# A change to a kernel

A Trainium2 kernel in raw Bass. Each change is traced through the code before it is run; then its result is given, and at the end why.

## The inputs

From the reference program:

~~~python
D_MODEL = 1024
BATCH = 1
SEQ = 256
DEPTH = 2
N_MIXERS = 4
D_FF = 2816
N_MOD = 9
EPS = 1e-6
Q_BLOCK = 128
GRID_W = 64
POOL_WINDOWS = (2, 4, 8, 16)
N_POOL = len(POOL_WINDOWS)
POOL_GROUP = D_MODEL // N_POOL
DIFF_HEADS = 8
DIFF_HEAD_DIM = D_MODEL // DIFF_HEADS // 2
DIFF_V_DIM = 2 * DIFF_HEAD_DIM
ROPE_THETA = 500000.0
ROT_DIM = DIFF_HEAD_DIM // 4
GQA_HEADS = 8
GQA_KV_HEADS = 2
GQA_HEAD_DIM = D_MODEL // GQA_HEADS
GQA_GROUP = GQA_HEADS // GQA_KV_HEADS
GQA_Q_DIM = GQA_HEADS * GQA_HEAD_DIM
GQA_KV_DIM = GQA_KV_HEADS * GQA_HEAD_DIM
AXIAL_THETA = 10000.0
AXIAL_DIM = GQA_HEAD_DIM // 2
CONV_WIDTH = 3
DEPTH_2 = 1
A_HEADS = 8
A_HEAD_DIM = 64
A_WIDTH = A_HEADS * A_HEAD_DIM
MOBA_BLOCK = 256
MOBA_TOPK = 3
MOBA_QCHUNK = 32
ROPE_THETA_2 = 10000.0
B_HEADS = 4
B_HEAD_DIM = 128
B_WIDTH = B_HEADS * B_HEAD_DIM
MLSTM_CHUNK = 64
CONV_WIDTH_2 = 4
D_FF_2 = ((8 * D_MODEL + 3 * 256 - 1) // (3 * 256)) * 256
NORM_EPS = 1e-6
IN_WIDTH = sum(IN_SIZES)
def setup_inputs(seed=0):
    out = dict(first_inputs(seed))
    for name, value in second_inputs(seed + 1).items():
        if name != "x":
            out[name + "_2"] = value
    return out
def setup_inputs(seed=0):
    import zlib
    import numpy as np
    out = dict(_drawn_inputs(seed))
    spreads = {}
    factors = {'norm_mix_g_2': 5.071,
     'b_igate_2': 200.0,
     'mlstm_norm_g_2': 23.625,
     'norm_ffn_g_2': 11.063,
     'norm_final_g_2': 21.585}
    for name, (base, spread) in spreads.items():
        noise = np.random.default_rng([zlib.crc32(name.encode()), seed]).standard_normal(out[name].shape)
        drawn = base * np.exp(spread * noise) if base else spread * noise
        out[name] = __import__('jax').numpy.asarray(drawn.astype(out[name].dtype))
    for name, factor in factors.items():
        out[name] = (out[name] * factor).astype(out[name].dtype)
    return out
~~~

## The kernel

This version passes the check below. Parts that the changes do not touch are left out, as marked.

~~~python
import math
from collections import namedtuple
from contextlib import ExitStack
import numpy as np
import concourse.bass as bass
from concourse import mybir
F32 = mybir.dt.float32
F32R = mybir.dt.float32r
ALU = mybir.AluOpType
ACT = mybir.ActivationFunctionType
AX = mybir.AxisListType
P = 128
D = 1024
S = 256
TB = S // P
KT = D // P
# ... lines 17 to 19 left out
BLK = 512
# ... lines 21 to 24 left out
NMOD = 9
MCH = 512
A, B, T, M = 4, 5, 6, 7
# ... lines 28 to 36 left out
class Nth:
    def __init__(self, first, i=None, per=0):
        self.first, self.i, self.per = first, i, per
        self.at = first if i is None else i * per + first
    def back(self, k):
        return self.first - k if self.i is None else self.i * self.per + (self.first - k)
    def lap(self, size):
# ... lines 44 to 48 left out
    def next(self, name):
        n = self.n.get(name, 0)
        self.n[name] = n + 1
        if self.i is None:
            return Nth(n)
        return Nth(n, self.i, self.per[name])
    def seen(self, name):
        n = self.n.get(name, 0)
        return n if self.i is None else self.i * self.per[name] + n
# ... lines 58 to 98 left out
def build(nc, d, out):
    ctx = ExitStack()
    def sb(name, cols, dt=F32, parts=P):
        return ctx.enter_context(nc.sbuf_tensor(name, [parts, cols], dt))
    def sem(name):
        return ctx.enter_context(nc.semaphore(name))
    with ctx:
        ps = ctx.enter_context(nc.psum_tensor("ps", [P, 8, BLK], F32))
# ... lines 107 to 116 left out
        arena = sb("arena", 9984)
        ident = sb("ident", P)
        ones = sb("ones", P)
        cols = sb("cols", 104)
        modb = sb("modb", 2 * NMOD * KT)
        modc = sb("modc", 2 * NMOD * KT)
        scol = sb("scol", KT)
# ... lines 124 to 129 stand in the diff
        xnt = xn[:, :].rearrange("p (t n) -> p t n", t=TB)
        nth = nthi[:, :].rearrange("p (k s) -> p k s", k=KT)
        ntl = ntlo[:, :].rearrange("p (k s) -> p k s", k=KT)
        hth = hthi[:, :].rearrange("p (b k s) -> p b k s", b=2, k=2)
        htl = htlo[:, :].rearrange("p (b k s) -> p b k s", b=2, k=2)
        C_NORM, C_C, C_MIX, C_FFN, C_CONV = 0, 48, 56, 64, 72
# ... lines 136 to 142 left out
        class Arena:
            def __init__(self):
                self.at = 0
            def take(self, n, parts=P):
                self.at += n
                assert self.at <= 9984, self.at
                return arena[0:parts, self.at - n:self.at]
# ... lines 150 to 155 stand in the diff
        row = arena[:, 9984 - D:9984]
        ar = Arena()
        ar.at = 4 * MCH * 2 + MCH + TB * FFW
        padded = ar.take(2 * (S + 16)).rearrange("p (k s) -> p k s", k=2)
        win = [ar.take(2 * (S + 16)).rearrange("p (k s) -> p k s", k=2) for _ in range(2)]
# ... lines 161 to 182 left out
        ar.at = rest
# ... lines 184 to 186 left out
        ar.at = rest
# ... lines 188 to 201 left out
        raw_landed = [sem(f"raw_landed{i}") for i in range(RAW)]
        w_hi, w_lo, w_used = sem("w_hi"), sem("w_lo"), sem("w_used")
        filled = {b: sem(f"filled{b}") for b in (A, B, T, M)}
        drained = {b: sem(f"drained{b}") for b in (A, B, T, M)}
        sums_done = sem("sums_done")
        sums_read = [sem("sums_read0"), sem("sums_read1")]
        silu_done = sem("silu_done")
# ... lines 209 to 220 stand in the diff
            sem("row_landed"), sem("edge_landed"), sem("attn_landed"), sem("mix_landed"), sem("late_landed"))
        consts_set, cact_ready = sem("consts_set"), sem("cact_ready")
        out_done, y_ready = sem("out_done"), sem("y_ready")
        dve_chain, pool_chain, act_chain = sem("dve_chain"), sem("pool_chain"), sem("act_chain")
        pool_diff, pool_hi, pool_lo = sem("pool_diff"), sem("pool_hi"), sem("pool_lo")
        lam_prod, lam_exp = sem("lam_prod"), sem("lam_exp")
        roped = sem("roped")
        top_ready, probs_ready, mix_ready, head_out, out_copied = (
            sem("top_ready"), sem("probs_ready"), sem("mix_ready"), sem("head_out"), sem("out_copied"))
        heads_v, heads_rstd, heads_normed = sem("heads_v"), sem("heads_rstd"), sem("heads_normed")
        conv_in, conv_sum, conv_out, conv_done = sem("conv_in"), sem("conv_sum"), sem("conv_out"), sem("conv_done")
        gated = sem("gated")
        mask_landed, attention_over = sem("mask_landed"), sem("attention_over")
        rows_step, rows_act, rows_done = sem("rows_step"), sem("rows_act"), sem("rows_done")
        hb_ready, den_abs = sem("hb_ready"), sem("den_abs")
        den_ready, decay_in, decay_out = sem("den_ready"), sem("decay_in"), sem("decay_out")
        y_done, merged = sem("y_done"), sem("merged")
        def kn(w, k0, k, c0, n):
            return w.rearrange("(k p) n -> p k n", p=P)[:, k0:k0 + k, c0:c0 + n]
        ffns = [(d["ffn_w_gu"][0, 0], d["ffn_w_down"][0, 0]), (d["ffn_w_gu"][0, 1], d["ffn_w_down"][0, 1]),
# ... lines 241 to 248 stand in the diff
        pool_pieces = [(d["pool_w"].rearrange("g (k p) n -> p (g k) n", p=P), 8)]
        qkv_pieces = pieces_of_matrix(d["diff_w_qkv"], range(0, 3 * D, BLK))
        wo_pieces = pieces_of_matrix(d["diff_w_o"], (0, BLK))
# ... lines 252 to 263 left out
        class Chain:
            def __init__(self, eng, s):
                self.eng, self.s, self.n = eng, s, 0
            def link(self, ins):
                ins.then_inc(self.s, 1)
                self.n += 1
            def wait(self):
                self.eng.wait_ge(self.s, self.n)
# ... lines 272 to 274 left out
        def _(sp):
            n = Tally()
            def free_slot(p):
                if p.i is not None or p.first >= RAW:
                    sp.wait_ge(w_hi, p.back(RAW - 2))
                    sp.wait_ge(w_lo, p.back(RAW - 2))
                s = p.first % RAW
                return raw[:, s * PIECE:(s + 1) * PIECE], raw_landed[s]
            def load_gu(w, j, k0):
                dst, landed = free_slot(n.next("piece"))
                dst = dst.rearrange("p (k g n) -> p k g n", k=4, g=2)
                src = w.rearrange("(k p) (g n) -> p k g n", p=P, g=2)
                for g in range(2):
                    sp.dma_start(dst[:, :, g, :], src[:, k0:k0 + 4, g, bass.ds(j * FFW, FFW)]).then_inc(landed, 16)
            def load_down(w, j):
                dst, landed = free_slot(n.next("piece"))
                dst = dst.rearrange("p (k n) -> p k n", k=2)
                src = w.rearrange("(j k p) n -> p k j n", p=P, k=2)
# ... lines 293 to 295 left out
            def ffn(f):
                gu, down = ffns[f]
# ... lines 298 to 306 left out
                load_down(down, STEPS - 1)
            def matrix(pieces):
                for src, k in pieces:
                    dst, landed = free_slot(n.next("piece"))
                    dst = dst.rearrange("p (k n) -> p k n", k=k)
# ... lines 312 to 317 stand in the diff
            sp.dma_start(prow[64:72, :], d["norm_ffn_g_2"].rearrange("a (k p) -> (a k) p", p=P)).then_inc(prm_landed, 16)
            sp.dma_start(prow[72:104, :], d["conv_w_2"].rearrange("a j (k p) -> (a j k) p", p=P)).then_inc(prm_landed, 16)
            for l in range(2):
                sp.dma_start(brow[l], d["mod_b"][l, :].rearrange("(k p) -> k p", p=P)).then_inc(prm_landed, 16)
            sp.dma_start(ident[:, :], d["ident"]).then_inc(ident_landed, 16)
            sp.dma_start(x, d["x"][0].rearrange("(t p) n -> p t n", p=P)).then_inc(x_landed, 16)
# ... lines 324 to 335 left out
            for t in range(TB):
                sp.wait_ge(y_ready, t + 1)
                sp.dma_start(out[0, t * P:(t + 1) * P, :], xnt[:, t, :]).then_inc(out_done, 16)
            sp.wait_ge(out_done, 16 * TB)
        @block.tensor
        def _(pe):
            n = Tally()
            def piece():
                p = n.next("piece")
                pe.wait_ge(w_lo, p.back(-2))
                s = p.first % RING
                return whi[:, s * PIECE:(s + 1) * PIECE], wlo[:, s * PIECE:(s + 1) * PIECE]
            def bank(b):
                f = n.next(b)
                if f.first:
                    pe.wait_ge(drained[b], f.at)
                return ps[:, b, :]
            def three(o, hi, lo, wh, wl, start, stop):
                pe.matmul(o, hi, wh, start=start, stop=False)
                pe.matmul(o, hi, wl, start=False, stop=False)
                return pe.matmul(o, lo, wh, start=False, stop=stop)
            def turned(t, h, first):
                pe.wait_ge(nt_lo, 4 * first + 2 * t + h + 1)
            def columns(kt, first):
                o = [None, None]
                for h in range(kt // 4):
                    wh, wl = piece()
                    wh = wh.rearrange("p (k n) -> p k n", k=4)
                    wl = wl.rearrange("p (k n) -> p k n", k=4)
                    for t in range(TB):
                        if h == 0:
                            o[t] = bank((A, B)[t])
                        if first is not None:
                            turned(t, h, first)
                        for k in range(4):
                            kk = 4 * h + k
                            mm = three(o[t], nth[:, kk, t * P:(t + 1) * P], ntl[:, kk, t * P:(t + 1) * P],
                                       wh[:, k, :], wl[:, k, :], kk == 0, kk == kt - 1)
                        if t == 0 and h == kt // 4 - 1:
                            mm.then_inc(filled[A], 1)
                    mm.then_inc(w_used, 1)
# ... lines 377 to 379 left out
            def down(par, start, stop, s=None):
                wh, wl = piece()
                wh = wh.rearrange("p (k h n) -> p k h n", k=2, h=2)
                wl = wl.rearrange("p (k h n) -> p k h n", k=2, h=2)
                for t in range(TB):
                    if start:
                        sums_free(t, s)
                    for h in range(2):
                        for k in range(2):
                            mm = three(ps[:, 2 * t + h, :], hth[:, par, k, t * P:(t + 1) * P],
                                       htl[:, par, k, t * P:(t + 1) * P], wh[:, k, h, :], wl[:, k, h, :],
                                       start and k == 0, stop and k == 1)
# ... lines 392 to 397 stand in the diff
                o = bank(T)
                for k in range(2):
                    for t in range(TB):
                        mm = pe.transpose(o[:, (2 * k + t) * P:(2 * k + t + 1) * P],
                                          sil[:, t, k * P:(k + 1) * P], ident[:, :])
                mm.then_inc(filled[T], 1)
            def sum_chunk():
                c = n.next("chunk")
                pe.wait_ge(acc_step, c.at * KT + KT)
                o = bank(M)
# ... lines 408 to 413 stand in the diff
                for h, b in enumerate((M, T)):
                    pe.matmul(bank(b), ones[:, :], xn[:, h * BLK:(h + 1) * BLK], start=True, stop=True)\
                      .then_inc(filled[b], 1)
# ... lines 417 to 440 stand in the diff
                step(1, True)
                if MOD_LOOP[f][2][0]:
                    sum_chunk()
                with pe.Fori(0, (STEPS - 3) // 2) as i:
                    n.enter(i, pe_turn(f))
                    for e in range(2):
                        step(e, False)
# ... lines 448 to 454 stand in the diff
                    gate_rows()
# ... lines 456 to 466 stand in the diff
                wl = wl.rearrange("p (k n) -> p k n", k=KT)
                s = n.next("sums").at
                for t in range(TB):
# ... lines 470 to 476 left out
                    if t == 0:
                        mm.then_inc(sums_done, 1)
                mm.then_inc(w_used, 1)
            def onto_sums(halves, first, k0=0):
                s = n.next("sums").at
                for c in range(2):
                    for h in range(halves):
                        wh, wl = piece()
                        wh = wh.rearrange("p (k n) -> p k n", k=4)
                        wl = wl.rearrange("p (k n) -> p k n", k=4)
                        for t in range(TB):
# ... lines 488 to 490 left out
                            for k in range(4):
                                kk = k0 + 4 * h + k
                                mm = three(ps[:, 2 * t + c, :], nth[:, kk, t * P:(t + 1) * P],
                                           ntl[:, kk, t * P:(t + 1) * P], wh[:, k, :], wl[:, k, :],
                                           h == 0 and k == 0, h == halves - 1 and k == 3)
                            if c == 1 and h == halves - 1 and t == 0:
                                mm.then_inc(sums_done, 1)
# ... lines 498 to 504 stand in the diff
                pe.wait_ge(drained[B], n.seen(B))
                def scores(h):
                    o = bank(T)
                    for i, c0 in enumerate((0, D)):
# ... lines 509 to 511 left out
                    mm.then_inc(filled[T], 1)
                    pe.wait_ge(drained[T], n.seen(T))
                    for c, b in enumerate((A, B)):
# ... lines 515 to 519 left out
                        mm.then_inc(filled[b], 1)
                def mix(h):
# ... lines 522 to 527 left out
                    mm.then_inc(filled[M], 1)
# ... lines 529 to 548 left out
            def second_mix():
                first = n.next("turned").at
                pe.wait_ge(mix_landed, 16 * 4)
                o = bank(M)
                for t in range(TB):
                    for k in range(KT):
# ... lines 555 to 561 stand in the diff
                    pe.wait_ge(conv_in, 2 * b + 2)
                    for t in range(TB):
                        o = bank((T, M)[t])
                        for q in range(4):
                            mm = pe.transpose(o[:, q * P:(q + 1) * P], convin[:, t, q * P:(q + 1) * P], ident[:, :])
                        mm.then_inc(filled[(T, M)[t]], 1)
# ... lines 568 to 571 left out
                for r in range(HA // 2):
# ... lines 573 to 577 left out
                    mm.then_inc(filled[T], 1)
                    pe.wait_ge(drained[T], n.seen(T))
                    for e in range(2):
# ... lines 581 to 584 left out
                        pe.matmul(o[:, P:3 * P], qkTa[rows, P:S], qkTa[rows, S:2 * S], start=True, stop=True)\
                          .then_inc(filled[A], 1)
# ... lines 587 to 590 left out
                        mm.then_inc(filled[M], 1)
# ... lines 592 to 614 left out
                for h in range(HB):
# ... lines 616 to 626 left out
                    pe.matmul(o[:, 129:258], scT[:, S:S + P], vbx[:, 1, h, :], start=False, stop=True)\
                      .then_inc(filled[B], 1)
# ... lines 629 to 632 left out
                first = n.next("turned").at
# ... lines 634 to 641 left out
            def for_b(first):
                wh, wl = piece()
                wh = wh.rearrange("p (k n) -> p k n", k=4)
                wl = wl.rearrange("p (k n) -> p k n", k=4)
                for t in range(TB):
# ... lines 647 to 651 left out
                    if t == 0:
                        mm.then_inc(filled[A], 1)
                mm.then_inc(w_used, 1)
            pe.sem_inc(w_used, 1)
            pe.wait_ge(prm_landed, 16 * 7)
            pe.wait_ge(ident_landed, 16)
            o = bank(A)
            pe.transpose(o[:, 0:NROWS], prow[0:NROWS, :], ident[0:NROWS, 0:NROWS])
# ... lines 660 to 667 stand in the diff
            pool()
            turn_join()
            ffn(1, True)
# ... lines 671 to 681 left out
        def _(act):
            n = Tally()
            own = Chain(act, act_chain)
            def make_hi():
                p = n.next("piece")
                act.wait_ge(raw_landed[p.first % RAW], p.lap(RAW) * 32 + 32)
                if p.i is not None or p.first >= RING:
                    act.wait_ge(w_used, p.back(RING - 2))
# ... lines 690 to 692 left out
            def split(k):
                for _ in range(k):
                    make_hi()
            def full(b):
                f = n.next(b)
                act.wait_ge(filled[b], (n.next("small B") if b == B else f).at + 1)
                return ps[:, b, :]
# ... lines 700 to 715 left out
            def step(par, k, ahead=3):
                steps(None, k, ahead)
                inner_hi(par)
# ... lines 719 to 731 left out
            def join(split_too=True, squared=1):
                n.next("join")
                for t in range(TB):
                    for _ in range(squared):
                        squares(t)
                    for h in range(2):
# ... lines 738 to 741 left out
                        if split_too:
                            act.wait_ge(drained[b], f.at + 1)
                            nc.scalar.activation(nth[:, 4 * h:4 * h + 4, t * P:(t + 1) * P],
                                                 xnt[:, t, h * BLK:(h + 1) * BLK].rearrange("p (k s) -> p k s", k=4),
                                                 ACT.Copy).then_inc(nt_hi, 1)
            def turned_hi():
                for t in range(TB):
                    for h in range(2):
                        o = full(((A, B), (T, M))[t][h])
                        nc.scalar.activation(nth[:, 4 * h:4 * h + 4, t * P:(t + 1) * P],
                                             o.rearrange("p (k s) -> p k s", k=4), ACT.Copy).then_inc(nt_hi, 1)
            def skip_chunks(k):
                for _ in range(k):
                    n.next(M)
# ... lines 756 to 770 left out
                    gate_rows(0.5)
            def pool():
                for g in range(4):
# ... lines 774 to 779 stand in the diff
                for b in range(6):
                    split(2)
                    f = n.next(A)
                    act.wait_ge(filled[A], f.at + 1)
# ... lines 784 to 822 left out
            def second_mix():
# ... lines 824 to 874 left out
                act.wait_ge(filled[T], n.seen(T))
                own.link(nc.scalar.activation(va_rows[0], ps[0:4, T, S:2 * S], ACT.Abs))
                own.wait()
                own.link(nc.scalar.activation(va_rows[0], va_rows[0], ACT.Exp, scale=-1.0))
                own.wait()
# ... lines 880 to 902 left out
                for c in range(2):
                    n.next(A)
                    n.next(B)
                    split(1)
# ... lines 907 to 914 stand in the diff
            join()
            ffn(0, True)
            join(False)
# ... lines 918 to 933 left out
        def _(dve):
# ... lines 935 to 944 left out
            def split(k):
                for _ in range(k):
                    make_lo()
            def full(b):
                f = n.next(b)
                dve.wait_ge(filled[b], (n.next("small B") if b == B else f).at + 1)
                return ps[:, b, :]
            def full_with_piece(b, pieces_behind):
                n.next(b)
                dve.wait_ge(w_used, n.seen("piece") - (pieces_behind - 1))
                return ps[:, b, :]
            def add_chunk():
                c = n.next("chunk")
                for k in range(KT):
                    if k % 4 == 0:
                        dve.wait_ge(mod_landed[k // 4], c.at * 16 + 16)
                    src = mraw[k // 4][:, k % 4, :]
                    if k == 0:
                        e = v.tensor_scalar(acc, src, cact[:, 0:1], None, ALU.mult)
                    else:
                        dve.wait_ge(acc_step, c.at * KT + k)
                        e = v.scalar_tensor_tensor(acc, src, cact[:, k:k + 1], acc, ALU.mult, ALU.add)
                    e.then_inc(acc_step, 1)
            def keep_chunk(at):
# ... lines 969 to 974 stand in the diff
                for t, b in enumerate((A, B)):
                    if t == 0:
                        f = n.next(A)
# ... lines 978 to 984 left out
            def inner_lo(par):
                f = n.next(T)
                dve.wait_ge(ht_hi, n.next("inner").at + 1)
                at = slice(par * BLK, (par + 1) * BLK)
                v.tensor_tensor(htlo[:, at], ps[:, T, :], hthi[:, at].bitcast(F32), ALU.subtract)\
# ... lines 990 to 999 stand in the diff
                turns = (STEPS - 1) // 2 - (f == 4)
                with dve.Fori(0, turns) as i:
                    n.enter(i, {"piece": 6, A: 2, B: 2, T: 2, "silu": 4, "inner": 2,
                                **({M: per, "chunk": per} if per else {})})
# ... lines 1004 to 1024 left out
            def joined(t, gated, by_piece):
                s = n.next("sums 0") if t == 0 else n.next("sums 1")
                if t == 0:
                    dve.wait_ge(sums_done, s.at + 1)
                else:
                    dve.wait_ge(w_used, n.seen("piece") - (by_piece - 1))
                o = ps[:, 2 * t:2 * t + 2, :].rearrange("p b n -> p (b n)")
                if gated:
# ... lines 1033 to 1035 left out
                    v.tensor_tensor(xnt[:, t, :], o, gate[:, :], ALU.mult).then_inc(sums_read[t], 1)
# ... lines 1037 to 1039 left out
                else:
                    v.tensor_tensor(x[:, t, :], x[:, t, :], o, ALU.add).then_inc(sums_read[t], 1)
                    dve.wait_ge(sums_read[t], s.at + 1)
            def join(g_cols, shift=None, scale=None, sums=True, gated=True, by_piece=2, split_too=True,
                     final=False):
                if scale is not None:
                    own.link(v.scalar_tensor_tensor(scol[:, :], scale, 1.0, g_cols, ALU.add, ALU.mult))
                    own.wait()
                    g_cols = scol[:, :]
                for t in range(TB):
                    if sums:
                        joined(t, gated, by_piece)
                        if gated:
                            own.wait()
# ... lines 1054 to 1057 left out
                    if final:
                        r, nx = n.next("rstd"), n.next("x")
                        if t == 0:
                            dve.wait_ge(row_landed, 32)
                        dve.wait_ge(rstd_done, r.at + 1)
# ... lines 1063 to 1071 stand in the diff
                        for q in range(4):
                            k = 4 * h + q
                            e = v.tensor_scalar(xnt[:, t, k * P:(k + 1) * P], o[:, q * P:(q + 1) * P],
                                                g_cols[:, k:k + 1], None if shift is None else shift[:, k:k + 1],
                                                ALU.mult, *(() if shift is None else (ALU.add,)))
                        e.then_inc(drained[b], 1)
                    if split_too:
                        for h in range(2):
                            dve.wait_ge(nt_hi, n.next("turned half").at + 1)
                            at = nth[:, 4 * h:4 * h + 4, t * P:(t + 1) * P]
                            v.tensor_tensor(ntl[:, 4 * h:4 * h + 4, t * P:(t + 1) * P],
                                            xnt[:, t, h * BLK:(h + 1) * BLK].rearrange("p (k s) -> p k s", k=4),
                                            at.bitcast(F32), ALU.subtract).then_inc(nt_lo, 1)
            def turned_lo():
                for t in range(TB):
                    for h in range(2):
# ... lines 1088 to 1091 left out
                        dve.wait_ge(nt_hi, n.next("turned half").at + 1)
                        v.tensor_tensor(ntl[:, 4 * h:4 * h + 4, t * P:(t + 1) * P],
                                        ps[:, b, :].rearrange("p (k s) -> p k s", k=4),
                                        nth[:, 4 * h:4 * h + 4, t * P:(t + 1) * P].bitcast(F32), ALU.subtract)\
                         .then_inc(nt_lo, 1)
                        v.engine_nop().then_inc(drained[b], 1)
            def pool():
# ... lines 1099 to 1101 left out
                for g, w in enumerate(WINDOWS):
                    own.wait()
# ... lines 1104 to 1106 left out
                    own.wait()
                    src, lo, hi = padded, 1, S + 16
                    own.link(v.tensor_tensor(win[0][:, :, 1:hi], src[:, :, 0:hi - 1], src[:, :, 1:hi], ALU.add))
                    for j in range(1, g + 1):
                        m = 1 << (j - 1)
                        src, dst = win[(j - 1) % 2], win[j % 2]
                        lo, hi = lo + m, hi - m
                        own.wait()
                        own.link(v.tensor_tensor(dst[:, :, lo:hi], src[:, :, lo - m:hi - m], src[:, :, lo + m:hi + m],
                                                 ALU.add))
                    own.wait()
# ... lines 1118 to 1124 left out
                    own.wait()
                    diff = win[(g + 1) % 2][:, :, 8:8 + S]
                    v.scalar_tensor_tensor(diff, o[:, :, 8:8 + S], 1.0 / w, padded[:, :, 8:8 + S],
                                           ALU.mult, ALU.subtract).then_inc(pool_diff, 1)
                    dve.wait_ge(pool_hi, g + 1)
# ... lines 1130 to 1135 stand in the diff
                dve.wait_ge(drained[M], n.seen(M))
                dve.wait_ge(drained[T], n.seen(T))
                dve.wait_ge(row_landed, 16)
                own.link(v.tensor_tensor(gate[:, :], gate[:, :], row, ALU.mult))
                own.wait()
            def diff_attention():
# ... lines 1142 to 1150 left out
                own.wait()
# ... lines 1152 to 1155 left out
                own.wait()
                own.link(v.tensor_scalar(lam[:, 5:6], lam[:, 4:5], LAM_INIT, None, ALU.subtract))
                own.wait()
# ... lines 1159 to 1195 left out
            def second_mix():
# ... lines 1197 to 1208 left out
                for b in range(2):
# ... lines 1210 to 1220 left out
                    for q in range(4):
# ... lines 1222 to 1228 left out
                        for j in range(4):
                            tap = cols[:, C_CONV + 8 * j + k:C_CONV + 8 * j + k + 1]
                            src = pad[:, j:j + S]
# ... lines 1232 to 1344 left out
                for t in range(TB):
                    s = n.next("sums 0") if t == 0 else n.next("sums 1")
                    if t == 0:
                        dve.wait_ge(sums_done, s.at + 1)
                    else:
                        dve.wait_ge(w_used, n.seen("piece") - 1)
# ... lines 1351 to 1354 left out
                for c in range(2):
# ... lines 1356 to 1364 left out
                    own.wait()
# ... lines 1366 to 1368 left out
                own.wait()
# ... lines 1370 to 1372 left out
                split(4)
            v.engine_nop().then_inc(w_lo, 1)
            o = full(A)
            v.tensor_copy(cols[:, :], o[:, 0:NROWS]).then_inc(cols_copied, 1)
# ... lines 1377 to 1387 stand in the diff
            join(*modulated(0, 0), sums=False)
            ffn(0, True)
            join(*modulated(0, 1), split_too=False)
# ... lines 1391 to 1403 left out
            for t in range(TB):
# ... lines 1405 to 1410 left out
                dve.wait_ge(rstd_done, r.at + 1)
# ... lines 1412 to 1414 left out
        def _(pool):
# ... lines 1416 to 1418 left out
            def load_chunk(layer, chunk):
                c = n.next("chunk")
                src = d["mod_w"][layer].rearrange("(k p) n -> p k n", p=P)
                for h in range(2):
                    if c.first:
# ... lines 1424 to 1429 stand in the diff
                layer, first, pat = MOD_LOOP[f]
                per = sum(pat)
                if per:
                    with pool.Fori(0, (STEPS - 1) // 2) as i:
                        n.enter(i, {"chunk": per})
                        for k in range(per):
                            load_chunk(layer, i * per + (first + k))
                        n.leave((STEPS - 1) // 2)
            def diagonals(layer, v):
# ... lines 1439 to 1445 stand in the diff
                        pool.wait_ge(sq_done, r + 1)
                        g.tensor_scalar(ss[:, t:t + 1], ss[:, t:t + 1], 1.0 / D, EPS, ALU.mult, ALU.add)\
                         .then_inc(rstd_v, 1)
# ... lines 1449 to 1454 stand in the diff
                own.link(g.tensor_scalar(hss[:, 0:k], hss[:, 0:k], 1.0 / width, EPS, ALU.mult, ALU.add))
                own.wait()
                g.tensor_tensor(hss[:, 0:k], hss[:, 0:k], power[:, 0:1].to_broadcast([P, k]), ALU.pow)\
                 .then_inc(heads_rstd, 1)
            def rope(x1, x2, cos, sin, tmp):
                own.wait()
# ... lines 1461 to 1464 left out
                own.wait()
                g.tensor_tensor(x1, tmp[0], tmp[1], ALU.subtract)
                own.link(g.tensor_tensor(x2, tmp[2], tmp[3], ALU.add))
            def skip(k=1, **kw):
                for name, b in (("a", A), ("b", B), ("t", T), ("m", M)):
                    n.n[b] = n.n.get(b, 0) + kw.get(name, 0) * k
# ... lines 1471 to 1476 left out
            def diag_of(layer, v):
                pool.wait_ge(drained[M], n.seen(M))
                diagonals(layer, v)
                skip(t=1, m=1)
            g.memset(power[:, :], -0.5).then_inc(consts_set, 1)
# ... lines 1482 to 1489 stand in the diff
            join()
# ... lines 1491 to 1497 stand in the diff
            ffn(1)
            pool.wait_ge(nt_lo, 8)
            diag_of(0, 8)
# ... lines 1501 to 1506 left out
            pool.wait_ge(nt_lo, 12)
# ... lines 1508 to 1512 left out
            pool.wait_ge(nt_lo, 16)
            pool.wait_ge(attn_landed, 48)
            for t in range(TB):
# ... lines 1516 to 1520 left out
                own.wait()
# ... lines 1522 to 1547 left out
            pool.wait_ge(nt_lo, 28)
            pool.wait_ge(mix_landed, 64)
            for t in range(TB):
# ... lines 1551 to 1555 left out
                own.wait()
# ... lines 1557 to 1564 left out
            skip(t=1, m=1)
            skip(HB, a=1, b=1, t=1)
            pool.wait_ge(drained[B], n.seen(B))
# ... lines 1568 to 1580 stand in the diff
    build(nc, args, out)
    result = run_bass_kernel_spmd(nc, [{f"in_{name}": a for name, a in arrays.items()}], core_ids=[0])
    return result.results[0]["out"]
~~~

## The check

Each version is built for the chip and then run in the instruction-level simulator with its race detector on. The run must end, and the outputs must be finite and agree with the reference within bounds. A version can fail by a data race, a semaphore race, a deadlock, NaN or inf, wrong values, a read of memory that it has not written, or a refusal by the build. The simulator fills memory that was never written with NaN and refuses most reads of bytes that still belong to an earlier tile.

## Change 1, to the kernel above

~~~diff
--- before.py
+++ after.py
@@ -124,6 +124,7 @@
         cact = sb("cact", KT)
         ss = sb("ss", 2)
         rstd = sb("rstd", 2)
+        rdiag = sb("rdiag", TB * P)
         power = sb("power", 2)
         small = sb("small", 96)
         x = xres[:, :].rearrange("p (t n) -> p t n", t=TB)
@@ -150,6 +151,8 @@
         ar = Arena()
         mraw = [ar.take(4 * MCH).rearrange("p (k n) -> p k n", k=4) for _ in range(2)]
         acc = ar.take(MCH)
+        mfirst = mraw + [arena[:, 5504 + 4 * MCH * i:5504 + 4 * MCH * (i + 1)].rearrange("p (k n) -> p k n", k=4)
+                         for i in range(2)]
         sil = ar.take(TB * FFW).rearrange("p (t n) -> p t n", t=TB)
         prow = ar.take(P)
         brow = [ar.take(P, 72) for _ in range(2)]
@@ -209,12 +212,13 @@
         h_ready = sem("h_ready")
         ht_hi, ht_lo = sem("ht_hi"), sem("ht_lo")
         mod_landed = [sem("mod_landed0"), sem("mod_landed1")]
-        mod_read = [sem("mod_read0"), sem("mod_read1")]
+        first_landed, first_used = [sem(f"first_landed{i}") for i in range(4)], sem("first_used")
+        c_landed = sem("c_landed")
         acc_step, acc_ready, acc_used, modc_ready = sem("acc_step"), sem("acc_ready"), sem("acc_used"), sem("modc_ready")
         diag_ready, gate_ready, gate_step = sem("diag_ready"), sem("gate_ready"), sem("gate_step")
         gate_used = sem("gate_used")
         x_ready, x_step, sq_done, rstd_v, rstd_done = sem("x_ready"), sem("x_step"), sem("sq_done"), sem("rstd_v"), sem("rstd_done")
-        xn_ready, hf_ready, nt_hi, nt_lo = sem("xn_ready"), sem("hf_ready"), sem("nt_hi"), sem("nt_lo")
+        rdiag_ready, hf_ready, nt_hi, nt_lo = sem("rdiag_ready"), sem("hf_ready"), sem("nt_hi"), sem("nt_lo")
         x_landed, prm_landed, ident_landed = sem("x_landed"), sem("prm_landed"), sem("ident_landed")
         cols_copied = sem("cols_copied")
         row_landed, edge_landed, attn_landed, mix_landed, late_landed = (
@@ -241,8 +245,9 @@
                 (d["ffn_w_gu"][1, 0], d["ffn_w_down"][1, 0]), (d["ffn_w_gu"][1, 1], d["ffn_w_down"][1, 1]),
                 (d["w_gate_up_2"][0], d["w_down_2"][0])]
         MOD_FIRST = [(0, j) for j in range(4)]
-        MOD_STEP0 = [[(0, 4), (0, 5)], [(0, 16), (0, 17)], [(1, 10), (1, 11), (1, 17)], [], []]
-        MOD_LOOP = [(0, 6, (1, 1)), (1, 0, (1, 1)), (1, 12, (1, 0)), (0, 0, (0, 0)), (0, 0, (0, 0))]
+        MOD_STEP0 = [[(0, 4)], [(1, 11)], [(1, 17)], [], []]
+        MOD_LOOP = [(0, 5, (1, 1)), (1, 0, (1, 1)), (1, 12, (1, 0)), (0, 0, (0, 0)), (0, 0, (0, 0))]
+        MOD_POOL = [(0, 15), (0, 16), (0, 17), (1, 10)]
         in_blocks = [0, 512, 1024, 1536, 2048, 2560, 3072, 3592, 4104, 4616, 5128]
         def pieces_of_matrix(w, blocks, kt=KT):
             return [(kn(w, k0, 4, c0, BLK), 4) for c0 in blocks for k0 in range(0, kt, 4)]
@@ -312,6 +317,7 @@
                     for h in range(2):
                         sp.dma_start(dst[:, h * k // 2:(h + 1) * k // 2, :],
                                      src[:, h * k // 2:(h + 1) * k // 2, :]).then_inc(landed, 16)
+            sp.dma_start(cact[:, :], d["c_cols"]).then_inc(c_landed, 16)
             sp.dma_start(prow[0:48, :], d["norm_g"].rearrange("l j (k p) -> (l j k) p", p=P)).then_inc(prm_landed, 16)
             sp.dma_start(prow[48:56, :], d["c"].rearrange("a (k p) -> (a k) p", p=P)).then_inc(prm_landed, 16)
             sp.dma_start(prow[56:64, :], d["norm_mix_g_2"].rearrange("a (k p) -> (a k) p", p=P)).then_inc(prm_landed, 16)
@@ -392,6 +398,32 @@
                     if stop and t == 0:
                         mm.then_inc(sums_done, 1)
                 mm.then_inc(w_used, 1)
+            def down_piece():
+                wh, wl = piece()
+                return (wh.rearrange("p (k h n) -> p k h n", k=2, h=2),
+                        wl.rearrange("p (k h n) -> p k h n", k=2, h=2))
+            def down_block(w, par, t, stop):
+                wh, wl = w
+                for h in range(2):
+                    for k in range(2):
+                        mm = three(ps[:, 2 * t + h, :], hth[:, par, k, t * P:(t + 1) * P],
+                                   htl[:, par, k, t * P:(t + 1) * P], wh[:, k, h, :], wl[:, k, h, :],
+                                   False, stop and k == 1)
+                return mm
+            def first_columns(first):
+                w = [tuple(a.rearrange("p (k n) -> p k n", k=4) for a in piece()) for _ in range(2)]
+                for t, b in enumerate((A, B)):
+                    o = bank(b)
+                    for h in range(2):
+                        turned(t, h, first)
+                        for k in range(4):
+                            kk = 4 * h + k
+                            mm = three(o, nth[:, kk, t * P:(t + 1) * P], ntl[:, kk, t * P:(t + 1) * P],
+                                       w[h][0][:, k, :], w[h][1][:, k, :], kk == 0, kk == KT - 1)
+                        if t:
+                            mm.then_inc(w_used, 1)
+                        elif h:
+                            mm.then_inc(filled[A], 1)
             def turn_inner():
                 pe.wait_ge(drained[A], n.seen(A))
                 pe.wait_ge(drained[B], n.seen(B))
@@ -408,6 +440,15 @@
                 for q in range(MCH // P):
                     mm = pe.matmul(o[:, q:q + 1], acc[:, q * P:(q + 1) * P], ones[:, 0:1], start=True, stop=True)
                 mm.then_inc(filled[M], 1)
+            def own_chunk(h0, lap):
+                o = bank(M)
+                for h in range(2):
+                    pe.wait_ge(first_landed[h0 + h], 16 * lap)
+                    for q in range(MCH // P):
+                        for k in range(4):
+                            mm = pe.matmul(o[:, 4 * h + q:4 * h + q + 1], mfirst[h0 + h][:, k, q * P:(q + 1) * P],
+                                           cact[:, 4 * h + k:4 * h + k + 1], start=(k == 0), stop=(k == 3))
+                    mm.then_inc((first_used, filled[M])[h], 1)
             def gate_rows():
                 g = n.next("gate")
                 pe.wait_ge(diag_ready, g.at + 1)
@@ -417,24 +458,28 @@
             def turn_join():
                 j = n.next("join")
                 for t in range(TB):
-                    pe.wait_ge(xn_ready, j.at * 2 + t + 1)
+                    pe.wait_ge(rdiag_ready, j.at * 2 + t + 1)
                     for h in range(2):
-                        turn_half(xnt, t, h)
-            def turn_half(src, t, h):
+                        turn_half(x, t, h, rdiag[:, t * P:(t + 1) * P])
+            def turn_half(src, t, h, times=None):
                 b = ((A, B), (T, M))[t][h]
                 o = bank(b)
                 for q in range(4):
-                    mm = pe.transpose(o[:, q * P:(q + 1) * P], src[:, t, (4 * h + q) * P:(4 * h + q + 1) * P],
-                                      ident[:, :])
+                    tile = src[:, t, (4 * h + q) * P:(4 * h + q + 1) * P]
+                    if times is None:
+                        mm = pe.transpose(o[:, q * P:(q + 1) * P], tile, ident[:, :])
+                    else:
+                        mm = pe.matmul(o[:, q * P:(q + 1) * P], tile, times, start=True, stop=True)
                 mm.then_inc(filled[b], 1)
             def ffn(f, gated):
                 first, s = n.next("turned").at, n.next("sums").at
-                columns(KT, first)
+                first_columns(first)
                 turn_inner()
-                for _ in MOD_STEP0[f]:
-                    sum_chunk()
                 def step(par, start):
                     columns(KT, None)
+                    if start:
+                        for _ in MOD_STEP0[f]:
+                            sum_chunk()
                     pe.wait_ge(drained[T], n.seen(T))
                     down(1 - par, start, False, s)
                     turn_inner()
@@ -448,7 +493,11 @@
                         if MOD_LOOP[f][2][1 - e]:
                             sum_chunk()
                     n.leave((STEPS - 3) // 2)
-                step(0, False)
+                columns(KT, None)
+                pe.wait_ge(drained[T], n.seen(T))
+                before = down_piece()
+                down_block(before, 1, 0, False)
+                turn_inner()
                 if MOD_LOOP[f][2][1]:
                     sum_chunk()
                 if gated:
@@ -456,11 +505,16 @@
                     pe.wait_ge(drained[T], n.seen(T) - 1)
                 else:
                     pe.wait_ge(drained[T], n.seen(T))
-                down(0, False, True)
+                last = down_piece()
+                down_block(last, 0, 0, True).then_inc(sums_done, 1)
+                down_block(before, 1, 1, False).then_inc(w_used, 1)
+                down_block(last, 0, 1, True).then_inc(w_used, 1)
             def pe_turn(f):
                 k = sum(MOD_LOOP[f][2])
                 return {"piece": 6, A: 2, B: 2, T: 2, **({M: k, "chunk": k} if k else {})}
             def pool():
+                for j in range(4):
+                    own_chunk(0, 3 + j)
                 gate_rows()
                 wh, wl = piece()
                 wh = wh.rearrange("p (k n) -> p k n", k=KT)
@@ -498,7 +552,8 @@
                         mm.then_inc(w_used, 1)
             def diff_attention():
                 first = n.next("turned").at
-                for _ in range(6):
+                first_columns(first)
+                for _ in range(5):
                     columns(KT, first)
                 pe.wait_ge(roped, 2)
                 pe.wait_ge(drained[A], n.seen(A))
@@ -555,7 +610,8 @@
                         mm = pe.matmul(o[:, 8 * t:8 * t + 8], xnt[:, t, k * P:(k + 1) * P], w8[:, k, :],
                                        start=(k == 0), stop=(k == KT - 1))
                 mm.then_inc(filled[M], 1)
-                for b in range(3):
+                first_columns(first)
+                for b in range(2):
                     columns(KT, first)
                 for b in range(2):
                     columns(KT, first)
@@ -660,8 +716,9 @@
             pe.transpose(o[:, 128:200], brow[0][:, :], ident[0:72, 0:72])
             pe.transpose(o[:, 256:328], brow[1][:, :], ident[0:72, 0:72]).then_inc(filled[A], 1)
             pe.wait_ge(consts_set, 3)
-            for _ in MOD_FIRST:
-                sum_chunk()
+            pe.wait_ge(cact_ready, 1)
+            for j in range(4):
+                own_chunk(2 * (j % 2), j // 2 + 1)
             turn_join()
             ffn(0, True)
             turn_join()
@@ -774,6 +831,7 @@
                     act.wait_ge(pool_diff, g + 1)
                     src = win[(g + 1) % 2][:, :, 8:8 + S]
                     nc.scalar.activation(nth[:, 2 * g:2 * g + 2, :], src, ACT.Copy).then_inc(pool_hi, 1)
+                skip_chunks(len(MOD_POOL))
                 gate_rows(1.0)
                 split(1)
             def diff_attention():
@@ -907,8 +965,8 @@
                 turned_hi()
                 split(4)
             act.sem_inc(w_hi, 1)
-            act.wait_ge(cols_copied, 3)
-            nc.scalar.activation(cact[:, :], cols[:, C_C:C_C + KT], ACT.Silu).then_inc(cact_ready, 1)
+            act.wait_ge(c_landed, 16)
+            nc.scalar.activation(cact[:, :], cact[:, :], ACT.Silu).then_inc(cact_ready, 1)
             n.next(A)
             skip_chunks(len(MOD_FIRST))
             split(2)
@@ -969,6 +1027,11 @@
                 o = full(M)
                 v.tensor_tensor(modc[:, bass.ds(at, 4)], o[:, 0:4], modb[:, bass.ds(at, 4)], ALU.add)\
                  .then_inc(drained[M], 1)
+            def keep_own_chunk(at):
+                o = full(M)
+                own.link(v.tensor_tensor(modc[:, at:at + 4], o[:, 0:4], modb[:, at:at + 4], ALU.add))
+                own.wait()
+                v.tensor_tensor(modc[:, at:at + 4], o[:, 4:8], modc[:, at:at + 4], ALU.add).then_inc(drained[M], 1)
             def chunk_at(layer, chunk):
                 return layer * NMOD * KT + chunk * 4
             def inner(k, ahead=3):
@@ -990,10 +1053,11 @@
                  .then_inc(drained[T], 1)
             def ffn(f, gated):
                 split(3)
+                for _ in MOD_STEP0[f]:
+                    add_chunk()
                 inner(3)
                 inner_lo(0)
                 for l, c in MOD_STEP0[f]:
-                    add_chunk()
                     keep_chunk(chunk_at(l, c))
                 layer, first, pat = MOD_LOOP[f]
                 per = sum(pat)
@@ -1063,9 +1127,7 @@
                         v.scalar_tensor_tensor(x[:, t, :], x[:, t, :], rstd[:, t:t + 1], row, ALU.mult, ALU.mult)\
                          .then_inc(x_ready, 1)
                         dve.wait_ge(x_ready, nx.at + 1)
-                    r = n.next("rstd")
-                    dve.wait_ge(rstd_done, r.at + 1)
-                    v.tensor_scalar(xnt[:, t, :], x[:, t, :], rstd[:, t:t + 1], None, ALU.mult).then_inc(xn_ready, 1)
+                    n.next("rstd")
                     for h in range(2):
                         b = ((A, B), (T, M))[t][h]
                         o = full(b)
@@ -1130,6 +1192,7 @@
                     own.link(v.tensor_tensor(ntl[:, 2 * g:2 * g + 2, :], diff, nth[:, 2 * g:2 * g + 2, :].bitcast(F32),
                                              ALU.subtract))
                     v.engine_nop().then_inc(pool_lo, 1)
+                    keep_own_chunk(chunk_at(*MOD_POOL[g]))
                 split(1)
                 n.next(M)
                 n.next(T)
@@ -1377,11 +1440,10 @@
             v.tensor_copy(modb[:, 0:72], o[:, 128:200]).then_inc(cols_copied, 1)
             v.tensor_copy(modb[:, 72:144], o[:, 256:328]).then_inc(cols_copied, 1)
             v.engine_nop().then_inc(drained[A], 1)
-            dve.wait_ge(cact_ready, 1)
+            split(2)
+            dve.wait_ge(cols_copied, 3)
             for l, c in MOD_FIRST:
-                add_chunk()
-                keep_chunk(chunk_at(l, c))
-            split(2)
+                keep_own_chunk(chunk_at(l, c))
             def modulated(layer, j):
                 return norm_col(layer, j), mod_cols(layer, 3 * j), mod_cols(layer, 3 * j + 1)
             dve.wait_ge(drained[M], n.seen(M))
@@ -1424,6 +1486,13 @@
                         pool.wait_ge(acc_step, c.at * KT + (4 * h + 4 - KT))
                     pool.dma_start(mraw[h], src[:, 4 * h:4 * h + 4, bass.ds(chunk * MCH, MCH)])\
                         .then_inc(mod_landed[h], 16)
+            def load_own_chunk(layer, chunk, h0, used=None):
+                src = d["mod_w"][layer].rearrange("(k p) n -> p k n", p=P)
+                for h in range(2):
+                    if used is not None:
+                        pool.wait_ge((first_used, filled[M])[h], used[h])
+                    pool.dma_start(mfirst[h0 + h], src[:, 4 * h:4 * h + 4, chunk * MCH:(chunk + 1) * MCH])\
+                        .then_inc(first_landed[h0 + h], 16)
             def load_chunks(f):
                 for l, c in MOD_STEP0[f]:
                     load_chunk(l, c)
@@ -1439,7 +1508,7 @@
                 cols_ = mod_cols(layer, v)
                 g.tensor_tensor(diag, ident[:, :].unsqueeze(1).to_broadcast([P, KT, P]),
                                 cols_.unsqueeze(2).to_broadcast([P, KT, P]), ALU.mult).then_inc(diag_ready, 1)
-            def rms(times=1):
+            def rms(times=1, turn=True):
                 for t in range(TB):
                     for _ in range(times):
                         r = n.next("rstd").at
@@ -1449,6 +1518,10 @@
                         pool.wait_ge(rstd_v, r + 1)
                         g.tensor_tensor(rstd[:, t:t + 1], ss[:, t:t + 1], power[:, 0:1], ALU.pow)\
                          .then_inc(rstd_done, 1)
+                    if turn:
+                        pool.wait_ge(rstd_done, r + 1)
+                        g.tensor_scalar(rdiag[:, t * P:(t + 1) * P], ident[:, :], rstd[:, t:t + 1], None, ALU.mult)\
+                         .then_inc(rdiag_ready, 1)
             def pool_signal(s):
                 g.engine_nop().then_inc(s, 1)
             def head_rms(k, width):
@@ -1482,8 +1555,10 @@
             g.memset(ones[:, :], 1.0).then_inc(consts_set, 1)
             g.memset(small[:, :], 0.0).then_inc(consts_set, 1)
             pool.wait_ge(consts_set, 3)
-            for l, c in MOD_FIRST:
-                load_chunk(l, c)
+            for j, (l, c) in enumerate(MOD_FIRST):
+                load_own_chunk(l, c, 2 * (j % 2), None if j < 2 else (j - 1, j - 1))
+            pool.wait_ge(first_used, 4)
+            pool.wait_ge(filled[M], 4)
             skip(a=1, m=len(MOD_FIRST))
             pool.dma_start(row, broadcast(d["pool_scale"], D)).then_inc(row_landed, 16)
             pool.dma_start(edge.rearrange("p g e j -> p (g e j)"), d["edge"]).then_inc(edge_landed, 16)
@@ -1491,7 +1566,12 @@
             ffn(0)
             pool.wait_ge(nt_lo, 4)
             diag_of(0, 2)
+            pool.wait_ge(acc_step, KT * n.n["chunk"])
+            load_own_chunk(*MOD_POOL[0], 0)
             join()
+            for j in range(1, 4):
+                load_own_chunk(*MOD_POOL[j], 0, (4 + j, n.n[M] + j))
+            skip(m=4)
             pool.wait_ge(pool_lo, 4)
             diag_of(0, 5)
             join()
@@ -1568,13 +1648,14 @@
             head_rms(2 * HB, P)
             join()
             pool.dma_start(row, broadcast(d["norm_final_g_2"], D)).then_inc(row_landed, 16)
-            rms()
+            rms(turn=False)
 def kernel(**inputs):
     import concourse.bacc as bacc
     from concourse.bass_utils import run_bass_kernel_spmd
     nc = bacc.Bacc("TRN2", target_bir_lowering=False, num_devices=1)
     arrays = {name: np.ascontiguousarray(inputs[name]) for name in INPUTS}
     arrays.update(constants())
+    arrays["c_cols"] = np.ascontiguousarray(arrays["c"].reshape(KT, P).T)
     args = {name: nc.dram_tensor(f"in_{name}", a.shape, mybir.dt.from_np(a.dtype), kind="ExternalInput").ap()
             for name, a in arrays.items()}
     out = nc.dram_tensor("out", (1, S, D), F32, kind="ExternalOutput").ap()
~~~

### Trace

1. Hunks in order.
   - `rdiag`, 256 columns, is added.
   - `mfirst` is `mraw` plus two arena blocks at 5504.
   - Semaphores: `mod_read` and `xn_ready` go; `first_landed` ×4, `first_used`, `c_landed` and `rdiag_ready` come.
   - The chunk tables are redistributed, with a new `MOD_POOL`.
   - SP loads `cact` from `c_cols`.
   - PE gains `down_piece`, `down_block`, `first_columns` and `own_chunk`. `turn_join` multiplies `x` by `rdiag`. `sum_chunk` of the first step moves into `step(1, True)`, and the ffn tail is reordered.
   - ACT skips four M uses and applies Silu to `cact` in place.
   - DVE gains `keep_own_chunk`, moves `add_chunk` and `split(2)`, and drops the `xnt` scaling.
   - Pool gains `load_own_chunk`, the writes of `rdiag`, and waits.

2. Arena. `mraw` is 0..4096 and `acc` 4096..4608. `row` and `ar.at = 4 * MCH * 2 + MCH + TB * FFW` fit FFW = 2816/11 = 256, so `sil` ends at 5120, `prow` at 5248 and `brow` at 5504. `mfirst[2]` is 5504..7552 and `mfirst[3]` is 7552..9600. Does `mfirst[3]` collide with `row` (8960..9984)? The `row` DMA follows `pool.wait_ge(first_used, 4)` and `pool.wait_ge(filled[M], 4)`, so every read by PE is over. `padded` and `win` come later still.

3. Prologue counts. Chunks j = 0..3 use h0 = 0, 2, 0, 2 with laps 1, 1, 2, 2, so `first_landed[0]` must reach 16, then 32. The loads for j = 2 wait for (1, 1) and for j = 3 for (2, 2). These are the `first_used` and `filled[M]` values of chunks 0 and 1, the previous users of those buffers. No two of these chunk loads in flight share a semaphore.

4. `own_chunk` arithmetic. Column 4h+q accumulates k = 0..3 with `start=(k == 0)`. Groups run one after another in disjoint columns, so clearing the bits of finished groups costs nothing; by the Trainium skill's PSUM page only bits are cleared, not data. `c.reshape(KT, P).T` puts c[k·128+p] at [p, k], matching `"(k p) n -> p k n"`. DVE adds the halves with one PSUM input each and `own.wait()` between them. `modb` is covered by `dve.wait_ge(cols_copied, 3)`.

5. `cact`. ACT waits for `c_landed`, PE for `cact_ready`. DVE lost its own wait, but its first `add_chunk` comes after `keep_own_chunk` waited on PE matmuls that follow `pe.wait_ge(cact_ready, 1)`. Ordered.

6. Does the first `load_chunk` into `mraw`, with `c.first == 0` and so no wait, overwrite `mfirst[0]`? Pool has already waited for all four chunks. DVE, PE and Pool all start "chunk" at 0 now, so 16·1 and KT·1 agree.

7. Coverage. f0 gives (0,4) and 5..14 (five turns of two); `MOD_POOL` gives 15, 16, 17 and (1,10). f1 gives (1,11) and (1,0..9); f2 gives (1,17) and (1,12..16). All 36 occur once. `modulated(0, 2)` needs chunk 15. It is kept inside the pool loop, and `dve.wait_ge(drained[M], n.seen(M))` follows.

8. Moved `sum_chunk`. DVE runs `add_chunk`, `inner(3)`, `inner_lo(0)`, then `keep_chunk`. PE runs `first_columns`, `turn_inner`, the columns of step 1, then the sum. Step 1 needs A and B drained, which inner 0 does, and pieces 2 and 3, which `split(2)` and `split(3)` have supplied. Each list has at most one chunk, so `acc` is not overwritten before PE reads it. No cycle.

9. Pool-mixer chunks. Load 0 waits for `acc_step` at KT·chunks, so DVE has left `mraw`. Laps 3..6 follow laps 1 and 2. Loads j = 1..3 wait for `first_used` 5, 6, 7 and `filled[M]` at base + j, with the base taken after `join()`. PE's M uses there are the ffn chunks, the gate and the turn, then these; Pool's counting inside `join` and `ffn` is partly left out. `skip(m=4)` makes `diag_of(0, 5)` wait for all four drains before ffn(1) reloads `mraw`. ACT's `skip_chunks(len(MOD_POOL))` precedes its gate, as on PE.

10. `rdiag`. Out[ch, tok] = Σ x[t, ch]·diag, which is x·rstd transposed, one complete group per column block, in fp32. Pool waits `rstd_done >= r + 1` before reading `rstd`. Has Pool seen `ident` land? Its wait on `filled[M]` follows PE's `ident_landed`. For x, `rdiag_ready` follows the squares, which follow x. The next write of `rdiag` follows a later sum from PE, whose matmuls finish in program order by the skill's TensorE page. `rms(turn=False)` leaves out the last use, where no turn happens, and the index `j.at * 2 + t + 1` counts one increment per t even with `times=2`.

11. Removing `xn_ready` also removes DVE's `rstd_done` wait. DVE now writes the turned halves into `xnt` only after `full(b)`, which follows PE's `rdiag_ready` and so the squares and `rstd`. DVE still calls `n.next("rstd")`, so its counts hold.

12. `first_columns`. It takes two pieces at once. `w_used` rises at t = 1 for each h, after both token blocks have read that piece; `filled[A]` rises after t = 0. Waits on `w_used` for bank B still mean B is complete. It needs two ring slots at once, which two-piece splits already presume.

13. Tail order. t = 0 takes `before` par 1, then `last` par 0, then `sums_done`; t = 1 takes the same, with `w_used` after each. Banks 0 and 1 are read by DVE while PE writes 2 and 3. Both increments come after all reads of their piece, in piece order, and the last one serves `joined`.

14. Could deferring the `w_used` of `before` past `turn_inner` hang? Pieces per ffn: 2 + 3·10 + 1 = 33, with `before` number 31. `by_piece=2` implies DVE has split 35 at the join. Split 34 needs piece 34−RING used, and 30 are used beyond piece 0 before `turn_inner`, so RING ≥ 4 suffices. Bank B of inner 10 needs only `w_used` 32 (pieces through 30). If the final `inner` waited for 33 it would lock, since `turn_inner` needs its drain. The call and its `ahead` are left out, so this stays open and is not a finding.

15. Space. `rdiag` adds 1 KiB per partition; the total cannot be formed. The net gain is four semaphores. Operands are legal: Pool touches only SBUF.

16. Forecast: a pass. The riskiest new access is the `load_chunk` into `mraw` over `mfirst`, closed by `pool.wait_ge(filled[M], 4)` and later by the wait in `diag_of`. The residual risk is a hang at the reordered tail through unseen `w_used` waits.

Verdict before the run: it passes the check (chance of passing: 77 in 100).

### Result

The version passed the check.

## Why change 1 passed

A near version failed with a data race:

~~~text
PsumBankConflict: PSUM bank conflict (core 0): Activation READ(ps) and the earlier PE WRITE(ps) both use PSUM bank 7, partitions 0-31, and nothing orders them: the earlier instruction is PE instruction #1157 and engine Activation is only synchronized with PE instructions through #1141.
Prior Instruction I-1652 :  PE Matmult out=[dt.float32@ps_set+3587:[[4096, 128], [1, 1]]] in=[dt.float32@cact_set+3:[[8, 128], [1, 1]], dt.float32@arena_set+1920:[[9984, 128], [1, 128]]] start_tensor_calc=False stop_tensor_calc=True tile_size=(128, 128) tile_position=(0, 0)  update:S[first_used]++1
[cut]
~~~

From that version to this one:

~~~diff
--- before.py
+++ after.py
@@ -832,4 +832,5 @@
                     src = win[(g + 1) % 2][:, :, 8:8 + S]
                     nc.scalar.activation(nth[:, 2 * g:2 * g + 2, :], src, ACT.Copy).then_inc(pool_hi, 1)
+                skip_chunks(len(MOD_POOL))
                 gate_rows(1.0)
                 split(1)
~~~

The tightest place is the bank M bookkeeping. PE fills M four extra times in `pool()`, through `own_chunk`, before `gate_rows()`. ACT reads none of those fills, but its wait is a counted one: `full` waits for `filled[M]` at its own tally plus 1. `skip_chunks(len(MOD_POOL))` moves that tally on by four, so that ACT's gate waits for the gate's own fill.

Without that line ACT's wait is four too low, and the first `own_chunk` already meets it. The near version's message fits. `ps` offset 3587 is 7·512 + 3, so bank 7 = M, column 3. `cact` offset 3 and arena offset 1920 = 3·512 + 3·128 give h = 0, k = 3, q = 3, the last matmul of a first half, which increments `first_used`. ACT is synchronized only through #1141, 16 instructions before #1157. A half has 4·4 = 16 matmuls, so #1141 is likely the end of the preceding `own_chunk`, where `filled[M]` rises.

The deciding rule is in the code: `filled[M]` counts fills, so every counting engine must count each one before its next wait by tally for a later fill. The Trainium skill's PSUM page makes a PE write and a ScalarE read of one bank and quadrant at the same time a hardware error on a chip. The near version on a chip: not run. The body of ACT's `gate_rows` is left out.

The trace in hindsight. Step 9 decided it: "ACT's `skip_chunks(len(MOD_POOL))` precedes its gate, as on PE" names the protecting line, though not the four-fill shortfall it prevents; step 16 ranked another access as the riskiest. Steps 9, 12 and 14 rested partly on left-out lines: Pool's counting in `join`, the ring size, and the final `inner` call. The pass settles in the simulator the doubt in step 14 about a hang at the reordered tail, and the build shows that the space, whose total step 15 could not form, is enough.

To carry over. When a change adds fills of a PSUM bank whose semaphore several engines count, check on every engine that waits by tally, including those that never read the new fills, that its count advances by the same number before its next wait for a later fill.
